# A change to a kernel

A Trainium2 kernel in raw Bass. Each change is traced through the code before it is run; then its result is given, and at the end why.

## The inputs

From the reference program:

~~~python
D_MODEL = 1024
BATCH = 1
SEQ = 1024
DEPTH = 2
GRID_W = 64
CTX_LEN = 256
ROPE_THETA = 10000.0
Q_BLOCK = 128
EPS = 1e-6
HALF_WIDTH = D_MODEL // 2
A_HEAD_DIM = 64
A_HEADS = HALF_WIDTH // A_HEAD_DIM
A_KV_HEADS = 2
A_WIDTH = A_HEADS * A_HEAD_DIM
A_KV_WIDTH = A_KV_HEADS * A_HEAD_DIM
B_HEAD_DIM = 128
B_HEADS = HALF_WIDTH // B_HEAD_DIM
B_WIDTH = B_HEADS * B_HEAD_DIM
B_CONV = 3
B_CHUNK = 128
IN_EVEN = A_WIDTH + 2 * A_KV_WIDTH + 4 * B_WIDTH + 4 * B_HEADS
MIX_EVEN = A_WIDTH + B_WIDTH
C_HEAD_DIM = 64
C_V_DIM = 2 * C_HEAD_DIM
C_HEADS = HALF_WIDTH // C_V_DIM
C_WIDTH = C_HEADS * C_V_DIM
D_HEADS = 4
D_Q_LORA = 256
D_KV_LORA = 128
D_NOPE = 64
D_ROPE = 32
D_V_DIM = HALF_WIDTH // D_HEADS
D_WIDTH = D_HEADS * D_V_DIM
IN_ODD = 3 * C_WIDTH + D_Q_LORA + D_KV_LORA + D_ROPE
MIX_ODD = C_WIDTH + D_WIDTH
N_EXPERTS = 32
N_GROUPS = 4
TOP_K = 2
D_EXPERT = 512
MOE_BLOCK = 128
kernel_name = "hybrid_gqa_mlstm_diffattn_mla_moe_prefix_dit"
~~~

The reference program's inputs, by name, type and shape:

~~~text
x: float32 [1, 1024, 1024]
c: float32 [1, 1024]
ctx: float32 [1, 256, 1024]
c_ctx: float32 [1024]
w_ada: float32 [2, 1024, 6144]
b_ada: float32 [2, 6144]
g_mix: float32 [2, 1024]
g_ffn: float32 [2, 1024]
e_w_in: float32 [1, 1024, 2832]
e_w_out: float32 [1, 1024, 1024]
e_g_q: float32 [1, 64]
e_g_k: float32 [1, 64]
e_conv_w: float32 [1, 3, 1024]
e_conv_b: float32 [1, 1024]
e_b_gates: float32 [1, 16]
e_g_h: float32 [1, 512]
o_w_in: float32 [1, 1024, 1952]
o_w_out: float32 [1, 1024, 1024]
o_g_qc: float32 [1, 64]
o_g_kc: float32 [1, 64]
o_lam: float32 [1, 4, 64]
o_g_sub: float32 [1, 128]
o_g_cq: float32 [1, 256]
o_w_uq: float32 [1, 256, 384]
o_g_ckv: float32 [1, 128]
o_w_ukv: float32 [1, 128, 768]
o_g_qd: float32 [1, 96]
o_g_kd: float32 [1, 96]
w_router: float32 [1024, 32]
b_router: float32 [32]
w1: float32 [2, 32, 1024, 512]
w3: float32 [2, 32, 1024, 512]
w2: float32 [2, 32, 512, 1024]
~~~

## The kernel

This version passes the check below. Parts that the changes do not touch are left out, as marked.

~~~python
import math
from contextlib import ExitStack
import numpy as np
import concourse.bass as bass
from concourse import mybir
F32 = mybir.dt.float32
I32 = mybir.dt.int32
U32 = mybir.dt.uint32
F32R = mybir.dt.float32r
ALU = mybir.AluOpType
ACT = mybir.ActivationFunctionType
AX = mybir.AxisListType
P = 128
# ... lines 14 to 16 left out
T = SEQ + CTX
NT, NTC = T // P, CTX // P
NTL = NT - NTC
# ... lines 20 to 32 left out
NE, NG, DE = 32, 4, 512
PER = NE // NG
HALF = P // 2
NPAIR = NE // 2
MAXB = 2 * T // HALF + NPAIR - 1
LISTW = MAXB + 1
RING = 16
PER_PAIR = 12
BIG = 1e30
class Count:
    def __init__(self, nc, name):
        self.sem, self.base, self.k = nc.alloc_semaphore(name), 0, 0
    def up(self, k=1):
        self.k += k
        return self.sem, k
# ... lines 48 to 53 left out
        self.base, self.k, self.per = self.start + i * per, 0, per
    def turned(self, turns):
        assert self.k == self.per, (self.k, self.per)
        self.base, self.k, self.start = self.start + turns * self.per, 0, None
# ... lines 58 to 91 left out
    layer, col = q // (NCHUNK // 2), q % (NCHUNK // 2) * 512
# ... lines 93 to 105 left out
        zT, qT = (ap[:, :, :].rearrange("p a t -> p (a t)") for ap in (L.zT, L.qT))
# ... lines 107 to 205 left out
    for first, second, op, at in ((cos, sin, ALU.subtract, 0), (sin, cos, ALU.add, 1)):
# ... lines 207 to 226 left out
    first = isinstance(i, int) and i == 0 and h == 0
# ... lines 228 to 237 left out
        S = Shared()
        qk = nc.alloc_sbuf_tensor("qk", [P, QK], F32)
        S.sq = nc.alloc_sbuf_tensor("sq", [P, QK], F32)
        S.nrm = nc.alloc_sbuf_tensor("nrm", [P, QK], F32)
        qkr = S.sq
        S.ra = nc.alloc_sbuf_tensor("ra", [P, AH + AKV, AD // 2], F32)
        S.rb = nc.alloc_sbuf_tensor("rb", [P, AH + AKV, AD // 2], F32)
        vo = nc.alloc_sbuf_tensor("vo", [P, 2 * BW], F32)
        S.ss = nc.alloc_sbuf_tensor("hn_ss", [P, 16], F32)
        S.r = nc.alloc_sbuf_tensor("hn_r", [P, 16], F32)
        S.s1 = nc.alloc_sbuf_tensor("hn_s1", [P, 16], F32)
        S.s2 = nc.alloc_sbuf_tensor("hn_s2", [P, 16], F32)
# ... lines 250 to 253 left out
        def s(name):
            return nc.alloc_semaphore("ep_" + name)
# ... lines 256 to 456 left out
    def s(name):
        return nc.alloc_semaphore("ml_" + name)
# ... lines 459 to 469 left out
        bc = arena[:, 0:4 * 2 * BH * P].rearrange("p (b n f) -> p b n f", b=4, n=2)
# ... lines 471 to 486 left out
        ps_c = nc.alloc_psum_tensor("ml_ps_c", [P, 2, 512], F32)
# ... lines 488 to 665 left out
                def own():
                    dve.wait_ge(*c.now())
# ... lines 668 to 804 left out
    tiles = list(range(NT))
# ... lines 806 to 836 left out
    def s(name):
        return nc.alloc_semaphore("ea_" + name)
# ... lines 839 to 960 left out
                def own():
                    dve.wait_ge(*c.now())
# ... lines 963 to 1016 left out
def mix_out(nc, g, A, layer, M, R):
    tag = f"mo{layer}_"
    HW = 512
    def s(name):
        return nc.alloc_semaphore(tag + name)
    tiles = [(tile0 + j, kind) for count, tile0, kind in M.sections for j in range(2 * count)]
    N = len(tiles)
# ... lines 1024 to 1027 left out
    NROW = 3 * len(kinds)
    NH = 1 if M.turned else 2
    with nc.cleanup_on_exit():
        w = nc.alloc_sbuf_tensor(tag + "w", [P, KD, D], F32)
        wr = nc.alloc_sbuf_tensor(tag + "wr", [P, KD, NE], F32)
        rows = nc.alloc_sbuf_tensor(tag + "rows", [P, NROW, D], F32)
# ... lines 1034 to 1036 left out
        f = nc.alloc_sbuf_tensor(tag + "f", [P, 2, D], F32)
        sq = nc.alloc_sbuf_tensor(tag + "sq", [P, 4, HW], F32)
        nh = N * M.heads
# ... lines 1040 to 1045 stand in the diff
        ps_r = nc.alloc_psum_tensor(tag + "ps_r", [P, 512], F32)
        c = Count(nc, tag + "dve_step")
        pc = Count(nc, tag + "pool_step")
# ... lines 1049 to 1056 left out
        r_done, lg_ready, lg_used = s("r_done"), s("lg_ready"), s("lg_used")
        ps_row = (ps_o[:, :], ps_c[:, :, :].rearrange("p a n -> p (a n)"))
        groups = [(0, 2)] + [(a, min(a + 4, N)) for a in range(2, N, 4)]
        with nc.Block() as block:
            @block.sync
            def _(sp):
                if M.gate is not None:
                    sp.dma_start(M.gate[:, 0:2, :], M.gate_rows[:, 0:2, :]).then_inc(gate_in[0], 16)
                for n in range(4):
                    if M.turned and n < 2:
                        for h in range(2):
                            at = h * HW // 2 + 2 * n * HALF
                            sp.dma_start(w[h * HALF:(h + 1) * HALF, 2 * n:2 * n + 2, :],
                                         M.w_out[at:at + 2 * HALF, :].rearrange("(k p) d -> p k d", p=HALF)).then_inc(w_in[n], 16)
                    else:
                        sp.dma_start(w[:, 2 * n:2 * n + 2, :], M.w_out[2 * n * P:(2 * n + 2) * P, :].rearrange("(k p) d -> p k d", p=P)).then_inc(w_in[n], 16)
                for n in range(4):
                    sp.dma_start(x[:, n, :], M.x_from(tiles[n][0])).then_inc(x_in[n], 16)
# ... lines 1075 to 1077 left out
                for n, (tile, kind) in enumerate(tiles):
# ... lines 1079 to 1081 left out
                    sp.dma_start(R.f_dram[tile * P:(tile + 1) * P, :], f[:, n % 2, :]).then_inc(f_st[n % 2], 16)
                    if n + 4 < N:
                        sp.wait_ge(x_st[n % 4], 16 * (n // 4 + 1))
                        sp.dma_start(x[:, n % 4, :], M.x_from(tiles[n + 4][0])).then_inc(x_in[n % 4], 16)
                for b in range(4):
                    sp.wait_ge(x_st[b], 16 * len(range(b, N, 4)))
                for b in range(2):
                    sp.wait_ge(f_st[b], 16 * len(range(b, N, 2)))
            @block.gpsimd
# ... lines 1091 to 1096 stand in the diff
                    r3 = r.rearrange("p (n d) -> p n d", n=M.heads)
                    own()
                    pool.tensor_tensor(r3, r3, rs[:, n * M.heads:(n + 1) * M.heads].unsqueeze(2).to_broadcast([P, M.heads, HW // M.heads]), ALU.mult).then_inc(*pc.up())
                    own()
                    last = pool.tensor_tensor(r3, r3, M.gain, ALU.mult)
                    if M.gate is not None:
# ... lines 1103 to 1106 left out
                        last = pool.tensor_tensor(r, r, M.gate[:, n, :], ALU.mult)
# ... lines 1108 to 1209 left out
            def _(dve):
                def own():
                    dve.wait_ge(*c.now())
                hd = HW // M.heads
                for a, b in groups:
                    own()
                    part, at = M.rows[:, tiles[a][0]:tiles[b - 1][0] + 1, :], slice(a * M.heads, b * M.heads)
                    dve.tensor_tensor(sq[:, 0:b - a, :], part, part, ALU.mult).then_inc(*c.up())
                    own()
                    dve.tensor_reduce(ss[:, at].rearrange("p (t n) -> p t n", t=b - a), sq[:, 0:b - a, :].rearrange("p t (n d) -> p t n d", d=hd),
                                      AX.X, ALU.add).then_inc(*c.up())
                    own()
                    dve.tensor_scalar(ss[:, at], ss[:, at], 1.0 / hd, EPS, ALU.mult, ALU.add).then_inc(*c.up())
# ... lines 1223 to 1231 stand in the diff
                    if n == 0:
                        dve.wait_ge(row_out, NROW)
                    if n > 1:
                        dve.wait_ge(f_st[h], 16 * (n // 2))
                        dve.wait_ge(f_done, 2 * (n - 1))
                    dve.tensor_tensor(f[:, h, :], ps_o[:, :], rows[:, base, :], ALU.mult).then_inc(o_free, 1)
# ... lines 1238 to 1247 left out
                    dve.tensor_tensor(f[:, h, :], f[:, h, :], rows[:, base + 2, :], ALU.add).then_inc(f_ready, 1)
# ... lines 1249 to 1252 left out
    M = Shared()
    M.sections = [(1, 0, 1), (NTL // 2, NTC, 0)]
    M.w_out = A["e_w_out"][0]
    M.x_rows = lambda t: g.x_dram[t * P:(t + 1) * P, :]
    M.x_from = lambda t: A["ctx"][0, t * P:(t + 1) * P, :] if t < NTC else A["x"][0, (t - NTC) * P:(t - NTC + 1) * P, :]
    M.heads, M.rows = BH, L.hb[:, :, :]
    M.gain = g.bc["e_g_h"].rearrange("p (n d) -> p n d", d=BD)
    M.gate = L.qT[:, :, :].rearrange("p a t -> p (a t)").rearrange("p (n d) -> p n d", d=BW)
    M.gate_rows = g.vo_dram[:, BW:2 * BW].rearrange("(t p) n -> p t n", p=P)
    M.room = L.zT[:, 4:8, :].rearrange("p a t -> p (a t)")
    M.turned = lambda t, k: L.catT[:, k, t * P:(t + 1) * P]
    M.halves = (None, lambda t: L.hb[:, t, :])
    return M
def odd_front(nc, g, A, L, R):
# ... lines 1267 to 1272 left out
    def s(name):
        return nc.alloc_semaphore("of_" + name)
    with nc.cleanup_on_exit():
# ... lines 1276 to 1295 left out
        ps_a = nc.alloc_psum_tensor("of_ps_a", [P, 2, 512], F32)
# ... lines 1297 to 1407 left out
                def up(n):
                    pe.wait_ge(zt_out, n + 1)
                    pe.wait_ge(out["l"], n + 1)
                    pe.wait_ge(out["k"], n + 1)
                    if n:
                        pe.wait_ge(lt_out, n)
                    else:
                        pe.wait_ge(up_in, 32)
                    if lat(n):
                        for k in range(2):
                            pe.matmul(ps_r[:, bank["l"], 0:QW], zT[:, k, :], wuq[:, k, :], start=k == 0, stop=k == 1)
                    for half, ps in enumerate((ps_r[:, bank["k"], 0:KV], ps_x[:, 0, 0:KV])):
                        mm = pe.matmul(ps, zT[:, 2, :], wukv[:, half * KV:(half + 1) * KV], start=True, stop=True)
                    mm.then_inc(u_done, 1)
# ... lines 1422 to 1553 left out
                def own():
                    dve.wait_ge(*c.now())
# ... lines 1556 to 1666 left out
    units = [(t, kind, i) for t in range(NTL) for kind, i in
             (("diff", 0), ("latent", 0), ("diff", 1), ("diff", 2), ("latent", 1), ("diff", 3))]
# ... lines 1669 to 1680 left out
    def s(name):
        return nc.alloc_semaphore("oa_" + name)
# ... lines 1683 to 1780 left out
                def own():
                    dve.wait_ge(*c.now())
# ... lines 1783 to 1832 left out
def odd_mix(g, A, L):
    M = Shared()
    M.sections = [(NTL // 2, 0, 0)]
    M.w_out = A["o_w_out"][0]
    M.x_rows = lambda t: g.x_dram[t * P + CTX:(t + 1) * P + CTX, :]
    M.x_from = M.x_rows
    M.heads, M.rows = CH, L.cat[:, :, 0:CW]
    M.gain = L.gain["o_g_sub"].unsqueeze(1).to_broadcast([P, CH, CV])
    M.gate = None
    M.room = L.room[:, :]
    M.turned = None
    M.halves = (lambda t: L.cat[:, t, 0:CW], lambda t: L.cat[:, t, CW:])
# ... lines 1845 to 1859 stand in the diff
    code_i, units_i = sb("code_i", NE, I32), sb("units_i", NE, I32)
    spread, spread2, col = sb("spread", P), sb("spread2", P), sb("col", 16)
    col_i = sb("col_i", 2, I32)
    rounds, first, index = sb("rounds", NPAIR), sb("first", NPAIR), sb("index", NPAIR)
    half, base = sb("half", NE), sb("base", NE)
    place, place_i, lo, hi = sb("place", 2 * nt), sb("place_i", 2 * nt, I32), sb("lo", 2 * nt, I32), sb("hi", 2 * nt, I32)
# ... lines 1866 to 1871 stand in the diff
    ps_b = R.ps_u[:, 1, :]
    ps_c = R.ps_y[:, 0, :]
    ps_d = R.ps_y[:, 1, :]
    ps_l = R.ps_l[:, :]
    c = Count(nc, tag + "dve_step")
# ... lines 1877 to 1891 stand in the diff
    def _(sp):
        sp.wait_ge(R.tabled, 1)
# ... lines 1894 to 1898 left out
    def _(pe):
        pe.wait_ge(assigned, 1)
        pe.matmul(ps_b[:, 0:n], g.ones, tmp[:, 0:n], start=True, stop=True).then_inc(counted, 1)
        pe.matmul(ps_a[:, 0:n], g.consts[:, 2 * P:3 * P], tmp[:, 0:n], start=True, stop=True).then_inc(counted, 1)
        pe.wait_ge(ranked, 1)
        pe.matmul(ps_c[:, 0:NE], spread[0:NE, :], choose[0:NE, :], start=True, stop=True).then_inc(sorted_, 1)
        pe.wait_ge(based, 1)
        pe.matmul(ps_d[:, 0:NE], spread2[0:NE, :], g.ident[0:NE, 0:NE], start=True, stop=True).then_inc(base_in, 1)
        for a in range(2 * nt):
            if a % PIECE == 0:
                pe.wait_ge(low_in, a // PIECE + 1)
            mm = pe.matmul(ps_l[:, 0:LISTW], low[:, a * P:(a + 1) * P], high[:, a * LISTW:(a + 1) * LISTW], start=a == 0, stop=a == 2 * nt - 1)
        mm.then_inc(list_mm, 1)
    @block.vector
    def _(dve):
# ... lines 1914 to 2071 stand in the diff
        own()
        for k in range(2):
            dve.tensor_tensor(R.gate[:, 0:nt, k], gs[:, k * nt:(k + 1) * nt], gs[:, 3 * nt:4 * nt], ALU.mult).then_inc(*c.up())
        dve.wait_ge(list_mm, 1)
        dve.tensor_copy(R.list[:, :], ps_l[:, 0:LISTW]).then_inc(R.listed, 1)
def experts_of(sp, R, pair):
    return [sp.value_load(R.perm[0:1, bass.ds(pair * 2 + h, 1)], min_val=0, max_val=NE - 1) for h in range(2)]
# ... lines 2079 to 2089 left out
def experts(nc, g, A, layer, R, block):
# ... lines 2091 to 2093 left out
    def s(name):
        return nc.alloc_semaphore(tag + name)
    idx = nc.alloc_sbuf_tensor(tag + "idx", [P, 1], I32)
    xg = nc.alloc_sbuf_tensor(tag + "xg", [P, D], F32)
# ... lines 2098 to 2108 left out
    idx_done, idx_seen, gathered, x_turned, x_act, x_dve = s("idx_done"), s("idx_seen"), s("gathered"), s("x_turned"), s("x_act"), s("x_dve")
# ... lines 2110 to 2115 left out
    def _(sp):
# ... lines 2117 to 2125 left out
            pair(0, u)
        with sp.Fori(1, NPAIR // TURN) as i:
            for u in range(TURN):
# ... lines 2129 to 2142 stand in the diff
            gather(nc.s_assert_within(gb + 1, 1, MAXB, skip_runtime_bounds_check_because="a round more than there are, which nothing reads"))
        pool.wait_ge(gathered, total * 16 + 16)
        pool.sem_inc(idx_seen, 1)
    @block.tensor
    def _(pe):
        pe.sem_inc(x_dve, 1)
        pe.sem_inc(y_act, 1)
        pe.sem_inc(y_dve, 1)
        def turn_x(gb, half):
            if half == 0:
                pe.wait_ge(gathered, gb * 16 + 16)
# ... lines 2154 to 2164 left out
        def round_of(i, u, gb, last):
# ... lines 2166 to 2174 left out
            for k in range(KD):
# ... lines 2176 to 2179 left out
                for h in range(2):
                    rows = slice(h * HALF, (h + 1) * HALF)
# ... lines 2182 to 2186 left out
            for f in range(2):
                for k in range(KD):
                    if k % 2 == 0 and f == 0:
                        take(4 + k // 2)
                    for h in range(2):
                        rows = slice(h * HALF, (h + 1) * HALF)
# ... lines 2193 to 2203 left out
            for k in range(4):
# ... lines 2205 to 2209 left out
                for half in range(2):
                    for h in range(2):
                        rows = slice(h * HALF, (h + 1) * HALF)
# ... lines 2213 to 2281 left out
def combine(nc, g, A, layer, M, R):
    tag = f"cb{layer}_"
    def s(name):
        return nc.alloc_semaphore(tag + name)
    with nc.cleanup_on_exit():
        kinds = sorted({sec[2] for sec in M.sections})
        rows = nc.alloc_sbuf_tensor(tag + "rows", [P, len(kinds), D], F32)
# ... lines 2289 to 2295 left out
        for count, tile0, kind in M.sections:
            pairs += [(tile0 + 2 * j, kind) for j in range(count)]
        with nc.Block() as block:
# ... lines 2299 to 2307 left out
            def _(pool):
                for n, (tile, kind) in enumerate(pairs):
                    for h in range(2):
# ... lines 2311 to 2313 left out
                        for k in range(2):
                            pool.indirect_dma_start(out=y[:, b, k, :], out_offset=None, in_=R.y_dram,
                                                    in_offset=bass.IndirectOffsetOnAxis(R.dest[:, 2 * (tile + h) + k:2 * (tile + h) + k + 1].bitcast(U32), 0)).then_inc(y_in[b], 16)
# ... lines 2317 to 2331 left out
                def own():
                    dve.wait_ge(*c.now())
# ... lines 2334 to 2350 left out
def ffn(nc, g, A, layer, M, R, nt, upto):
    with nc.cleanup_on_exit():
        with nc.cleanup_on_exit():
            R.list = nc.alloc_sbuf_tensor(f"list{layer}", [P, LISTW], I32)
            R.table = nc.alloc_sbuf_tensor(f"table{layer}", [P, NPAIR + 1], I32)
            R.perm = nc.alloc_sbuf_tensor(f"perm{layer}", [P, NE], I32)
            R.w = nc.alloc_sbuf_tensor(f"w_ring{layer}", [P, RING, 2, 1024], F32)
            R.w_in = [nc.alloc_semaphore(f"w_in{q}_{layer}") for q in range(RING)]
            R.ps_u = nc.alloc_psum_tensor(f"ps_u{layer}", [P, 2, 512], F32)
            R.ps_y = nc.alloc_psum_tensor(f"ps_y{layer}", [P, 2, 512], F32)
            R.ps_l = nc.alloc_psum_tensor(f"ps_l{layer}", [P, 512], F32)
            with nc.Block() as block:
                route(nc, g, A, layer, R, nt, block)
                experts(nc, g, A, layer, R, block)
            if upto in (5, 6):
                return
        if layer:
            combine(nc, g, A, layer, M, R)
def build(nc, A, out, upto=99, only=None):
    g = Shared()
    g.x_dram = nc.dram_tensor("x_stream", (T, D), F32, kind="Internal").ap()
    g.consts = nc.alloc_sbuf_tensor("consts_sb", [P, NCONST], F32)
    g.ident = g.consts[:, 0:P]
    g.ones = g.consts[:, P:2 * P]
    g.cols = nc.alloc_sbuf_tensor("cols", [P, COLS_B], F32)
    g.mod = nc.alloc_sbuf_tensor("mod", [P, 96, 2], F32)
    g.gain = nc.alloc_sbuf_tensor("gain", [P, 2, 2, KD, 2], F32)
    g.rope = nc.alloc_sbuf_tensor("rope_sb", [P, NT, 96], F32)
    g.gbc = nc.alloc_sbuf_tensor("gbc", [P, GB_N], F32)
    g.broadcasts = [(n, g.gbc[:, GB[n][0]:GB[n][0] + GB[n][1]]) for n in GB]
    g.bc = {n: g.gbc[:, GB[n][0]:GB[n][0] + GB[n][1]] for n in GB}
    g.vo_dram = nc.dram_tensor("vo_dram", (T, 2 * BW), F32, kind="Internal").ap()
    R = Shared()
    R.f_dram = nc.dram_tensor("f_dram", (T, D), F32, kind="Internal").ap()
    g.y_dram = R.y_dram = nc.dram_tensor("y_dram", (P * MAXB, D), F32, kind="Internal").ap()
    R.dest = nc.alloc_sbuf_tensor("dest", [P, 2 * NT], I32)
    R.gate = nc.alloc_sbuf_tensor("gate", [P, NT, 2], F32)
# ... lines 2388 to 2395 stand in the diff
        L.zT = nc.alloc_sbuf_tensor("zT", [P, 8, T], F32)
        L.cs = nc.alloc_sbuf_tensor("cs", [P, KD, 32], F32)
        L.ba = nc.alloc_sbuf_tensor("ba", [P, COLS_A], F32)
        L.pick = nc.alloc_sbuf_tensor("pick", [P, 2], F32)
        with nc.cleanup_on_exit():
# ... lines 2401 to 2406 left out
        if upto == 1:
            return
        L.hb = nc.alloc_sbuf_tensor("hb", [P, NT, BW], F32)
        if only is None or 2 in only:
            even_mlstm(nc, g, A, L)
        if upto == 2:
            return
        L.catT = L.zT[:, 0:4, :]
        even_attend(nc, g, A, L)
        if upto == 3:
            return
        M = even_mix(g, A, L)
# ... lines 2419 to 2427 stand in the diff
        L.gain = {n: L.go[:, GO[n][0]:GO[n][0] + GO[n][1]] for n in GO}
        L.neg_lam = nc.alloc_sbuf_tensor("neg_lam", [P, 1], F32)
        cat = nc.alloc_sbuf_tensor("cat1", [P, NTL * D], F32)
        L.cat = cat[:, :].rearrange("p (t d) -> p t d", d=D)
        L.scratch = cat[:, :]
        with nc.cleanup_on_exit():
            L.qcT = nc.alloc_sbuf_tensor("qcT", [P, CH, SEQ], F32)
            L.kcT = nc.alloc_sbuf_tensor("kcT", [P, CH, T], F32)
            L.qdT = nc.alloc_sbuf_tensor("qdT", [P, DH, SEQ], F32)
            L.kdT = nc.alloc_sbuf_tensor("kdT", [P, DH, T], F32)
            odd_front(nc, g, A, L, R)
            if upto in (11, 12):
# ... lines 2440 to 2445 left out
        L.room = nc.alloc_sbuf_tensor("room", [P, 5 * D], F32)
        M = odd_mix(g, A, L)
# ... lines 2448 to 2450 left out
    R.final = lambda t: out[0, t * P:(t + 1) * P, :]
    ffn(nc, g, A, 1, M, R, NTL, upto)
def places(vectors):
    at, out = 0, {}
    for name, width in vectors:
# ... lines 2456 to 2458 left out
GB, GB_N = places((("e_g_q", AD), ("e_g_k", AD), ("e_g_h", BW), ("e_b_gates", 4 * BH), ("b_router", NE)))
GO, GO_N = places((("o_g_qc", CD), ("o_g_kc", CD), ("o_g_sub", CV), ("o_g_cq", DQL), ("o_g_ckv", DKL), ("o_g_qd", DK),
                   ("o_g_kd", DK), ("o_lam", 4 * CD)))
NCONST = 6 * P
def constants():
# ... lines 2464 to 2466 left out
    consts = np.concatenate([np.eye(P, dtype=np.float32), np.ones((P, P), np.float32), upper, lower,
# ... lines 2468 to 2477 left out
    return consts, np.concatenate(rope, axis=1).astype(np.float32)
# ... lines 2479 to 2481 left out
def kernel(**inputs):
# ... lines 2483 to 2485 left out
    consts, rope = constants()
# ... lines 2487 to 2496 left out
~~~

## The check

Each version is built for the chip and then run in the instruction-level simulator with its race detector on. The run must end, and the outputs must be finite and agree with the reference within bounds. A version can fail by a data race, a semaphore race, a deadlock, NaN or inf, wrong values, a read of memory that it has not written, or a refusal by the build. The simulator fills memory that was never written with NaN and refuses most reads of bytes that still belong to an earlier tile.

## Change 1, to the kernel above

~~~diff
--- before.py
+++ after.py
@@ -1040,6 +1040,10 @@
         ss, rs, s1, s2 = (nc.alloc_sbuf_tensor(tag + n, [P, nh], F32) for n in ("ss", "rs", "s1", "s2"))
         xs = nc.alloc_sbuf_tensor(tag + "xs", [P, 2, 8], F32)
         lg = nc.alloc_sbuf_tensor(tag + "lg", [P, 2, NE], F32)
+        sel, sel2, key = (nc.alloc_sbuf_tensor(tag + n, [P, NE], F32) for n in ("sel", "sel2", "key"))
+        m1, m2, best = (nc.alloc_sbuf_tensor(tag + n, [P, NG], F32) for n in ("m1", "m2", "best"))
+        top, down = nc.alloc_sbuf_tensor(tag + "top", [P, 1], F32), nc.alloc_sbuf_tensor(tag + "down", [P, PER], F32)
+        down_in = s("down_in")
         ps_c = nc.alloc_psum_tensor(tag + "ps_c", [P, 2, 512], F32)
         ps_o = nc.alloc_psum_tensor(tag + "ps_o", [P, D], F32)
         ps_f = nc.alloc_psum_tensor(tag + "ps_f", [P, 2, 512], F32)
@@ -1091,6 +1095,7 @@
             def _(pool):
                 def own():
                     pool.wait_ge(*pc.now())
+                pool.iota(down[:, :], pattern=[[-1, PER]], base=PER, channel_multiplier=0, allow_small_or_imprecise_dtypes=True).then_inc(down_in, 1)
                 for n, (tile, kind) in enumerate(tiles):
                     pool.wait_ge(stats, 1 + sum(n >= a for a, _ in groups[1:]))
                     r = M.rows[:, tile, :]
@@ -1223,9 +1228,39 @@
                     rstd(dve, c, rs[:, at], ss[:, at], s1[:, at], s2[:, at])
                     own()
                     dve.sem_inc(stats, 1)
+                def first_of(src3, top, one3, width, groups):
+                    wide = [P, groups, width]
+                    own()
+                    dve.tensor_reduce(top, src3, AX.X, ALU.max).then_inc(*c.up())
+                    own()
+                    dve.tensor_tensor(one3, src3, top.unsqueeze(2).to_broadcast(wide), ALU.is_equal).then_inc(*c.up())
+                    own()
+                    key3 = key[:, 0:groups * width].rearrange("p (a e) -> p a e", e=width)
+                    dve.tensor_tensor(key3, one3, down[:, PER - width:PER].unsqueeze(1).to_broadcast(wide), ALU.mult).then_inc(*c.up())
+                    own()
+                    dve.tensor_reduce(best[:, 0:groups], key3, AX.X, ALU.max).then_inc(*c.up())
+                    own()
+                    dve.tensor_tensor(one3, key3, best[:, 0:groups].unsqueeze(2).to_broadcast(wide), ALU.is_equal).then_inc(*c.up())
                 def scores(n):
                     dve.wait_ge(lg_ready, n + 1)
+                    own()
                     dve.tensor_scalar(R.scores[:, tiles[n][0], :], lg[:, n % 2, :], 0.5, 0.5, ALU.mult, ALU.add).then_inc(lg_used, 1)
+                    dve.wait_ge(lg_used, n + 1)
+                    dve.tensor_tensor(sel[:, :], R.scores[:, tiles[n][0], :], g.bc["b_router"], ALU.add).then_inc(*c.up())
+                    if n == 0:
+                        dve.wait_ge(down_in, 1)
+                    ge = lambda ap: ap.rearrange("p (a e) -> p a e", e=PER)
+                    ones = [one[:, tiles[n][0] * NE:(tiles[n][0] + 1) * NE] for one in R.one]
+                    first_of(ge(sel[:, :]), m1[:, :], ge(ones[0]), PER, NG)
+                    own()
+                    dve.scalar_tensor_tensor(out=sel2[:, :], in0=ones[0], scalar=-BIG, in1=sel[:, :], op0=ALU.mult, op1=ALU.add).then_inc(*c.up())
+                    first_of(ge(sel2[:, :]), m2[:, :], ge(ones[1]), PER, NG)
+                    own()
+                    dve.tensor_tensor(m1[:, :], m1[:, :], m2[:, :], ALU.add).then_inc(*c.up())
+                    first_of(m1[:, :].unsqueeze(1), top[:, :], m2[:, :].unsqueeze(1), NG, 1)
+                    own()
+                    for one in ones:
+                        dve.tensor_tensor(ge(one), ge(one), m2[:, :].unsqueeze(2).to_broadcast([P, NG, PER]), ALU.mult).then_inc(*c.up())
                 for n, (tile, kind) in enumerate(tiles):
                     base, h = 3 * kinds.index(kind), n % 2
                     dve.wait_ge(o_done, n + 1)
@@ -1845,15 +1880,14 @@
     return M
 def route(nc, g, A, layer, R, nt, block):
     tag = f"rt{layer}_"
-    n, m = nt * NE, nt * NG
+    n = nt * NE
     PIECE = 5
     def s(name):
         return nc.alloc_semaphore(tag + name)
     def sb(name, cols, dt=F32):
         return nc.alloc_sbuf_tensor(tag + name, [P, cols], dt)
-    sel, one1, one2, key, tmp, gate_t = (sb(x, n) for x in ("sel", "one1", "one2", "key", "tmp", "gate_t"))
-    m1, m2, top, best = (sb(x, m) for x in ("m1", "m2", "top", "best"))
-    down = sb("down", PER)
+    sel, key, tmp, gate_t = (sb(x, n) for x in ("sel", "key", "tmp", "gate_t"))
+    one1, one2 = R.one
     gs = sb("gs", 4 * nt)
     count, ends, ones_e, number = sb("count", NE), sb("ends", NE), sb("ones_e", NE), sb("number", NE)
     code, diag, choose, units = sb("code", NE), sb("diag", NE), sb("choose", NE), sb("units", NE)
@@ -1866,6 +1900,7 @@
     lo_f, hi_f = sb("lo_f", 2 * nt), sb("hi_f", 2 * nt)
     rank_f, sixty_f = sb("rank_f", 2 * nt), sb("sixty_f", 2 * nt)
     tok, row_no = sb("tok", nt), sb("row_no", P)
+    keep = sb("keep", n)
     low = sb("low", 2 * nt * P)
     high = sb("high", 2 * nt * LISTW)
     ps_a = R.ps_u[:, 0, :]
@@ -1877,15 +1912,15 @@
     R.tabled, R.listed = s("tabled"), s("listed")
     consts, assigned, counted, ranked, sorted_, based, base_in, low_in, list_mm = (
         s("consts"), s("assigned"), s("counted"), s("ranked"), s("sorted"), s("based"), s("base_in"), s("low_in"), s("list_mm"))
-    def ge(ap):
-        return ap[:, 0:n].rearrange("p (a e) -> p a e", e=PER)
+    def et(ap):
+        return ap[:, 0:n].rearrange("p (e t) -> p t e", t=nt)
     def te(ap):
         return ap[:, 0:n].rearrange("p (t e) -> p t e", e=NE)
     def halves(ap):
         return ap[:, :].rearrange("p (n h) -> p n h", h=2)
     @block.gpsimd
     def _(pool):
-        for ap, pattern, base_at, step in ((down[:, :], [[-1, PER]], PER, 0), (index[:, :], [[1, NPAIR]], 0, 0), (number[:, :], [[1, NE]], 0, 0),
+        for ap, pattern, base_at, step in ((index[:, :], [[1, NPAIR]], 0, 0), (number[:, :], [[1, NE]], 0, 0),
                                            (halves(half), [[0, NPAIR], [HALF, 2]], 0, 0), (tok[:, :], [[P, nt]], 0, 1), (row_no[:, :], [[1, P]], 0, 0)):
             pool.iota(ap, pattern=pattern, base=base_at, channel_multiplier=step, allow_small_or_imprecise_dtypes=True).then_inc(consts, 1)
     @block.sync
@@ -1914,158 +1949,135 @@
         def own():
             dve.wait_ge(*c.now())
         dve.memset(ones_e[:, :], 1.0).then_inc(*c.up())
-        dve.tensor_tensor(te(sel), R.scores[:, 0:nt, :], g.bc["b_router"].unsqueeze(1).to_broadcast([P, nt, NE]), ALU.add).then_inc(*c.up())
-        dve.wait_ge(consts, 6)
-        def first_of(src3, top2, one3, count_, groups):
-            wide = [P, groups, count_]
+        dve.memset(keep[:, 0:n], 1.0).then_inc(*c.up())
+        own()
+        dve.memset(keep[:, 0:n].rearrange("p (e t) -> p e t", t=nt)[:, :, 0:1], 0.0).then_inc(*c.up())
+        dve.tensor_tensor(et(tmp), te(one1), te(one2), ALU.add).then_inc(assigned, 1)
+        dve.wait_ge(consts, 5)
+        dve.wait_ge(counted, 1)
+        dve.tensor_reduce(count[:, :], ps_b[:, 0:n].rearrange("p (e t) -> p e t", t=nt), AX.X, ALU.add).then_inc(*c.up())
+        own()
+        dve.scalar_tensor_tensor(out=code[:, :], in0=count[:, :], scalar=float(NE), in1=number[:, :], op0=ALU.mult, op1=ALU.add).then_inc(*c.up())
+        E_, rk, hf, tw, up_, at = (col[0:NE, k:k + 1] for k in range(6))
+        own()
+        dve.tensor_tensor(diag[0:NE, :], code[0:NE, :], g.ident[0:NE, 0:NE], ALU.mult).then_inc(*c.up())
+        own()
+        dve.tensor_reduce(E_, diag[0:NE, :], AX.X, ALU.add).then_inc(*c.up())
+        own()
+        dve.tensor_scalar(diag[0:NE, :], code[0:NE, :], E_, None, ALU.is_gt).then_inc(*c.up())
+        dve.tensor_scalar(spread[0:NE, :], g.ones[0:NE, :], E_, None, ALU.mult).then_inc(*c.up())
+        own()
+        dve.tensor_reduce(rk, diag[0:NE, :], AX.X, ALU.add).then_inc(*c.up())
+        own()
+        dve.tensor_copy(col_i[0:NE, 0:1], rk).then_inc(*c.up())
+        own()
+        dve.tensor_scalar(col_i[0:NE, 1:2], col_i[0:NE, 0:1], 1, None, ALU.bitwise_and).then_inc(*c.up())
+        own()
+        dve.tensor_copy(hf, col_i[0:NE, 1:2]).then_inc(*c.up())
+        own()
+        dve.tensor_tensor(tw, rk, hf, ALU.subtract).then_inc(*c.up())
+        own()
+        dve.tensor_scalar(up_, tw, -2.0, float(2 * NE - 2), ALU.mult, ALU.add).then_inc(*c.up())
+        dve.tensor_scalar(at, tw, 2.0, None, ALU.mult).then_inc(*c.up())
+        own()
+        dve.tensor_tensor(at, at, up_, ALU.min).then_inc(*c.up())
+        own()
+        dve.tensor_tensor(at, at, hf, ALU.add).then_inc(*c.up())
+        own()
+        dve.tensor_scalar(choose[0:NE, :], number[0:NE, :], at, None, ALU.is_equal).then_inc(*c.up())
+        own()
+        dve.sem_inc(ranked, 1)
+        dve.wait_ge(counted, 2)
+        dve.tensor_tensor(key[:, 0:n], ps_a[:, 0:n], tmp[:, 0:n], ALU.subtract).then_inc(*c.up())
+        dve.wait_ge(sorted_, 1)
+        dve.tensor_copy(code_i[:, :], ps_c[:, 0:NE]).then_inc(*c.up())
+        own()
+        dve.tensor_scalar(R.perm[:, :], code_i[:, :], NE - 1, None, ALU.bitwise_and).then_inc(*c.up())
+        dve.tensor_scalar(units_i[:, :], code_i[:, :], 5, None, ALU.logical_shift_right).then_inc(*c.up())
+        own()
+        dve.tensor_copy(units[:, :], units_i[:, :]).then_inc(*c.up())
+        own()
+        dve.tensor_scalar(units_i[:, :], units[:, :], float(HALF - 1), None, ALU.add).then_inc(*c.up())
+        own()
+        dve.tensor_scalar(units_i[:, :], units_i[:, :], 6, None, ALU.logical_shift_right).then_inc(*c.up())
+        own()
+        dve.tensor_copy(units[:, :], units_i[:, :]).then_inc(*c.up())
+        own()
+        dve.tensor_reduce(rounds[:, :], halves(units), AX.X, ALU.max).then_inc(*c.up())
+        own()
+        dve.tensor_scalar(rounds[:, :], rounds[:, :], 1.0, None, ALU.max).then_inc(*c.up())
+        own()
+        dve.tensor_tensor_scan(ends[:, 0:NPAIR], ones_e[:, 0:NPAIR], rounds[:, :], 0.0, ALU.mult, ALU.add).then_inc(*c.up())
+        own()
+        dve.tensor_tensor(first[:, :], ends[:, 0:NPAIR], rounds[:, :], ALU.subtract).then_inc(*c.up())
+        own()
+        dve.scalar_tensor_tensor(out=halves(base), in0=first[:, :].unsqueeze(2).to_broadcast([P, NPAIR, 2]),
+                                 scalar=float(P), in1=halves(half), op0=ALU.mult, op1=ALU.add).then_inc(*c.up())
+        own()
+        dve.tensor_tensor(diag[0:NE, :], choose[0:NE, :], base[0:NE, :], ALU.mult).then_inc(*c.up())
+        own()
+        dve.tensor_reduce(E_, diag[0:NE, :], AX.X, ALU.add).then_inc(*c.up())
+        own()
+        dve.tensor_scalar(spread2[0:NE, :], g.ones[0:NE, :], E_, None, ALU.mult).then_inc(based, 1)
+        dve.tensor_tensor(index[:, :], first[:, :], index[:, :], ALU.subtract).then_inc(*c.up())
+        own()
+        dve.scalar_tensor_tensor(out=index[:, :], in0=index[:, :], scalar=32.0, in1=rounds[:, :], op0=ALU.mult, op1=ALU.add).then_inc(*c.up())
+        own()
+        dve.tensor_scalar(R.table[:, 0:NPAIR], index[:, :], -1.0, None, ALU.add).then_inc(*c.up())
+        dve.tensor_copy(R.table[:, NPAIR:NPAIR + 1], ends[:, NPAIR - 1:NPAIR]).then_inc(*c.up())
+        own()
+        dve.sem_inc(R.tabled, 1)
+        dve.tensor_tensor(key[:, 0:n], key[:, 0:n], ps_b[:, 0:n], ALU.subtract).then_inc(*c.up())
+        dve.tensor_tensor_scan(sel[:, 0:n], keep[:, 0:n], ps_b[:, 0:n], 0.0, ALU.mult, ALU.add).then_inc(*c.up())
+        own()
+        dve.tensor_tensor(key[:, 0:n], key[:, 0:n], sel[:, 0:n], ALU.add).then_inc(*c.up())
+        dve.wait_ge(base_in, 1)
+        own()
+        dve.scalar_tensor_tensor(out=et(key), in0=ps_d[:, 0:NE].unsqueeze(1).to_broadcast([P, nt, NE]), scalar=2048.0, in1=et(key),
+                                 op0=ALU.mult, op1=ALU.add).then_inc(*c.up())
+        pl = place[:, :].rearrange("p (t k) -> p t k", k=2)
+        for k, one in enumerate((one1, one2)):
             own()
-            dve.tensor_reduce(top2, src3, AX.X, ALU.max).then_inc(*c.up())
+            dve.tensor_tensor(te(gate_t), te(one), et(key), ALU.mult).then_inc(*c.up())
             own()
-            dve.tensor_tensor(one3, src3, top2.unsqueeze(2).to_broadcast(wide), ALU.is_equal).then_inc(*c.up())
-            own()
-            key3 = key[:, 0:groups * count_].rearrange("p (a e) -> p a e", e=count_)
-            dve.tensor_tensor(key3, one3, down[:, PER - count_:PER].unsqueeze(1).to_broadcast(wide), ALU.mult).then_inc(*c.up())
-            own()
-            dve.tensor_reduce(best[:, 0:groups], key3, AX.X, ALU.max).then_inc(*c.up())
-            own()
-            dve.tensor_tensor(one3, key3, best[:, 0:groups].unsqueeze(2).to_broadcast(wide), ALU.is_equal).then_inc(*c.up())
-        first_of(ge(sel), m1[:, 0:m], ge(one1), PER, m)
-        own()
-        dve.scalar_tensor_tensor(out=tmp[:, 0:n], in0=one1[:, 0:n], scalar=-BIG, in1=sel[:, 0:n], op0=ALU.mult, op1=ALU.add).then_inc(*c.up())
-        first_of(ge(tmp), m2[:, 0:m], ge(one2), PER, m)
-        own()
-        dve.tensor_tensor(m1[:, 0:m], m1[:, 0:m], m2[:, 0:m], ALU.add).then_inc(*c.up())
-        first_of(m1[:, 0:m].rearrange("p (t g) -> p t g", g=NG), gs[:, 0:nt], m2[:, 0:m].rearrange("p (t g) -> p t g", g=NG), NG, nt)
-        for one in (one1, one2):
-            own()
-            dve.tensor_tensor(ge(one), ge(one), m2[:, 0:m].unsqueeze(2).to_broadcast([P, m, PER]), ALU.mult).then_inc(*c.up())
-        own()
-        dve.tensor_tensor(tmp[:, 0:n], one1[:, 0:n], one2[:, 0:n], ALU.add).then_inc(assigned, 1)
+            dve.tensor_reduce(pl[:, :, k], te(gate_t), AX.X, ALU.add).then_inc(*c.up())
+        own()
+        dve.tensor_copy(place_i[:, :], place[:, :]).then_inc(*c.up())
+        own()
+        dve.tensor_scalar(lo[:, :], place_i[:, :], 2047, None, ALU.bitwise_and).then_inc(*c.up())
+        dve.tensor_scalar(hi[:, :], place_i[:, :], 11, None, ALU.logical_shift_right).then_inc(*c.up())
+        own()
+        dve.tensor_copy(rank_f[:, :], lo[:, :]).then_inc(*c.up())
+        dve.tensor_scalar(lo[:, :], lo[:, :], 6, None, ALU.logical_shift_right).then_inc(*c.up())
+        dve.tensor_copy(hi_f[:, :], hi[:, :]).then_inc(*c.up())
+        own()
+        dve.tensor_copy(sixty_f[:, :], lo[:, :]).then_inc(*c.up())
+        dve.tensor_tensor(rank_f[:, :], rank_f[:, :], hi_f[:, :], ALU.add).then_inc(*c.up())
+        own()
+        dve.scalar_tensor_tensor(out=R.dest[:, 0:2 * nt], in0=sixty_f[:, :], scalar=float(HALF), in1=rank_f[:, :], op0=ALU.mult, op1=ALU.add).then_inc(*c.up())
+        own()
+        dve.tensor_scalar(lo[:, :], R.dest[:, 0:2 * nt], P - 1, None, ALU.bitwise_and).then_inc(*c.up())
+        dve.tensor_scalar(hi[:, :], R.dest[:, 0:2 * nt], 7, None, ALU.logical_shift_right).then_inc(*c.up())
+        own()
+        dve.tensor_copy(lo_f[:, :], lo[:, :]).then_inc(*c.up())
+        dve.tensor_copy(hi_f[:, :], hi[:, :]).then_inc(*c.up())
+        own()
+        h3 = high[:, :].rearrange("p (a b) -> p a b", b=LISTW)
+        dve.tensor_tensor(h3, row_no[:, 0:LISTW].unsqueeze(1).to_broadcast([P, 2 * nt, LISTW]), hi_f[:, :].unsqueeze(2).to_broadcast([P, 2 * nt, LISTW]), ALU.is_equal).then_inc(*c.up())
+        own()
+        h4 = high[:, :].rearrange("p (t b) -> p t b", b=2 * LISTW)
+        dve.tensor_tensor(h4, h4, tok[:, :].unsqueeze(2).to_broadcast([P, nt, 2 * LISTW]), ALU.mult).then_inc(*c.up())
+        own()
+        for a in range(0, 2 * nt, PIECE):
+            w = min(PIECE, 2 * nt - a)
+            dve.tensor_tensor(low[:, a * P:(a + w) * P].rearrange("p (a b) -> p a b", b=P), row_no[:, :].unsqueeze(1).to_broadcast([P, w, P]),
+                              lo_f[:, a:a + w].unsqueeze(2).to_broadcast([P, w, P]), ALU.is_equal).then_inc(low_in, 1)
         for k, one in enumerate((one1, one2)):
             own()
             dve.tensor_tensor(te(gate_t), te(one), R.scores[:, 0:nt, :], ALU.mult).then_inc(*c.up())
             own()
             dve.tensor_reduce(gs[:, k * nt:(k + 1) * nt], te(gate_t), AX.X, ALU.add).then_inc(*c.up())
-        dve.wait_ge(counted, 1)
-        dve.tensor_reduce(count[:, :], ps_b[:, 0:n].rearrange("p (t e) -> p e t", e=NE), AX.X, ALU.add).then_inc(*c.up())
-        own()
-        dve.scalar_tensor_tensor(out=code[:, :], in0=count[:, :], scalar=float(NE), in1=number[:, :], op0=ALU.mult, op1=ALU.add).then_inc(*c.up())
-        E_, rk, hf, tw, up_, at = (col[0:NE, k:k + 1] for k in range(6))
-        own()
-        dve.tensor_tensor(diag[0:NE, :], code[0:NE, :], g.ident[0:NE, 0:NE], ALU.mult).then_inc(*c.up())
-        own()
-        dve.tensor_reduce(E_, diag[0:NE, :], AX.X, ALU.add).then_inc(*c.up())
-        own()
-        dve.tensor_scalar(diag[0:NE, :], code[0:NE, :], E_, None, ALU.is_gt).then_inc(*c.up())
-        dve.tensor_scalar(spread[0:NE, :], g.ones[0:NE, :], E_, None, ALU.mult).then_inc(*c.up())
-        own()
-        dve.tensor_reduce(rk, diag[0:NE, :], AX.X, ALU.add).then_inc(*c.up())
-        own()
-        dve.tensor_copy(col_i[0:NE, 0:1], rk).then_inc(*c.up())
-        own()
-        dve.tensor_scalar(col_i[0:NE, 1:2], col_i[0:NE, 0:1], 1, None, ALU.bitwise_and).then_inc(*c.up())
-        own()
-        dve.tensor_copy(hf, col_i[0:NE, 1:2]).then_inc(*c.up())
-        own()
-        dve.tensor_tensor(tw, rk, hf, ALU.subtract).then_inc(*c.up())
-        own()
-        dve.tensor_scalar(up_, tw, -2.0, float(2 * NE - 2), ALU.mult, ALU.add).then_inc(*c.up())
-        dve.tensor_scalar(at, tw, 2.0, None, ALU.mult).then_inc(*c.up())
-        own()
-        dve.tensor_tensor(at, at, up_, ALU.min).then_inc(*c.up())
-        own()
-        dve.tensor_tensor(at, at, hf, ALU.add).then_inc(*c.up())
-        own()
-        dve.tensor_scalar(choose[0:NE, :], number[0:NE, :], at, None, ALU.is_equal).then_inc(*c.up())
-        own()
-        dve.sem_inc(ranked, 1)
-        dve.wait_ge(counted, 2)
-        dve.tensor_tensor(key[:, 0:n], ps_a[:, 0:n], tmp[:, 0:n], ALU.subtract).then_inc(*c.up())
-        dve.memset(sel[:, 0:NE], 0.0).then_inc(*c.up())
-        dve.wait_ge(sorted_, 1)
-        dve.tensor_copy(code_i[:, :], ps_c[:, 0:NE]).then_inc(*c.up())
-        own()
-        dve.tensor_scalar(R.perm[:, :], code_i[:, :], NE - 1, None, ALU.bitwise_and).then_inc(*c.up())
-        dve.tensor_scalar(units_i[:, :], code_i[:, :], 5, None, ALU.logical_shift_right).then_inc(*c.up())
-        own()
-        dve.tensor_copy(units[:, :], units_i[:, :]).then_inc(*c.up())
-        own()
-        dve.tensor_scalar(units_i[:, :], units[:, :], float(HALF - 1), None, ALU.add).then_inc(*c.up())
-        own()
-        dve.tensor_scalar(units_i[:, :], units_i[:, :], 6, None, ALU.logical_shift_right).then_inc(*c.up())
-        own()
-        dve.tensor_copy(units[:, :], units_i[:, :]).then_inc(*c.up())
-        own()
-        dve.tensor_reduce(rounds[:, :], halves(units), AX.X, ALU.max).then_inc(*c.up())
-        own()
-        dve.tensor_scalar(rounds[:, :], rounds[:, :], 1.0, None, ALU.max).then_inc(*c.up())
-        own()
-        dve.tensor_tensor_scan(ends[:, 0:NPAIR], ones_e[:, 0:NPAIR], rounds[:, :], 0.0, ALU.mult, ALU.add).then_inc(*c.up())
-        own()
-        dve.tensor_tensor(first[:, :], ends[:, 0:NPAIR], rounds[:, :], ALU.subtract).then_inc(*c.up())
-        own()
-        dve.scalar_tensor_tensor(out=halves(base), in0=first[:, :].unsqueeze(2).to_broadcast([P, NPAIR, 2]),
-                                 scalar=float(P), in1=halves(half), op0=ALU.mult, op1=ALU.add).then_inc(*c.up())
-        own()
-        dve.tensor_tensor(diag[0:NE, :], choose[0:NE, :], base[0:NE, :], ALU.mult).then_inc(*c.up())
-        own()
-        dve.tensor_reduce(E_, diag[0:NE, :], AX.X, ALU.add).then_inc(*c.up())
-        own()
-        dve.tensor_scalar(spread2[0:NE, :], g.ones[0:NE, :], E_, None, ALU.mult).then_inc(based, 1)
-        dve.tensor_tensor(index[:, :], first[:, :], index[:, :], ALU.subtract).then_inc(*c.up())
-        own()
-        dve.scalar_tensor_tensor(out=index[:, :], in0=index[:, :], scalar=32.0, in1=rounds[:, :], op0=ALU.mult, op1=ALU.add).then_inc(*c.up())
-        own()
-        dve.tensor_scalar(R.table[:, 0:NPAIR], index[:, :], -1.0, None, ALU.add).then_inc(*c.up())
-        dve.tensor_copy(R.table[:, NPAIR:NPAIR + 1], ends[:, NPAIR - 1:NPAIR]).then_inc(*c.up())
-        own()
-        dve.sem_inc(R.tabled, 1)
-        for t in range(1, nt):
-            own()
-            dve.tensor_tensor(sel[:, t * NE:(t + 1) * NE], sel[:, (t - 1) * NE:t * NE], ps_b[:, (t - 1) * NE:t * NE], ALU.add).then_inc(*c.up())
-        own()
-        dve.tensor_tensor(key[:, 0:n], key[:, 0:n], sel[:, 0:n], ALU.add).then_inc(*c.up())
-        dve.wait_ge(base_in, 1)
-        own()
-        dve.scalar_tensor_tensor(out=te(key), in0=ps_d[:, 0:NE].unsqueeze(1).to_broadcast([P, nt, NE]), scalar=2048.0, in1=te(key),
-                                 op0=ALU.mult, op1=ALU.add).then_inc(*c.up())
-        pl = place[:, :].rearrange("p (t k) -> p t k", k=2)
-        for k, one in enumerate((one1, one2)):
-            own()
-            dve.tensor_tensor(te(one), te(one), te(key), ALU.mult).then_inc(*c.up())
-            own()
-            dve.tensor_reduce(pl[:, :, k], te(one), AX.X, ALU.add).then_inc(*c.up())
-        own()
-        dve.tensor_copy(place_i[:, :], place[:, :]).then_inc(*c.up())
-        own()
-        dve.tensor_scalar(lo[:, :], place_i[:, :], 2047, None, ALU.bitwise_and).then_inc(*c.up())
-        dve.tensor_scalar(hi[:, :], place_i[:, :], 11, None, ALU.logical_shift_right).then_inc(*c.up())
-        own()
-        dve.tensor_copy(rank_f[:, :], lo[:, :]).then_inc(*c.up())
-        dve.tensor_scalar(lo[:, :], lo[:, :], 6, None, ALU.logical_shift_right).then_inc(*c.up())
-        dve.tensor_copy(hi_f[:, :], hi[:, :]).then_inc(*c.up())
-        own()
-        dve.tensor_copy(sixty_f[:, :], lo[:, :]).then_inc(*c.up())
-        dve.tensor_tensor(rank_f[:, :], rank_f[:, :], hi_f[:, :], ALU.add).then_inc(*c.up())
-        own()
-        dve.scalar_tensor_tensor(out=R.dest[:, 0:2 * nt], in0=sixty_f[:, :], scalar=float(HALF), in1=rank_f[:, :], op0=ALU.mult, op1=ALU.add).then_inc(*c.up())
-        own()
-        dve.tensor_scalar(lo[:, :], R.dest[:, 0:2 * nt], P - 1, None, ALU.bitwise_and).then_inc(*c.up())
-        dve.tensor_scalar(hi[:, :], R.dest[:, 0:2 * nt], 7, None, ALU.logical_shift_right).then_inc(*c.up())
-        own()
-        dve.tensor_copy(lo_f[:, :], lo[:, :]).then_inc(*c.up())
-        dve.tensor_copy(hi_f[:, :], hi[:, :]).then_inc(*c.up())
-        own()
-        h3 = high[:, :].rearrange("p (a b) -> p a b", b=LISTW)
-        dve.tensor_tensor(h3, row_no[:, 0:LISTW].unsqueeze(1).to_broadcast([P, 2 * nt, LISTW]), hi_f[:, :].unsqueeze(2).to_broadcast([P, 2 * nt, LISTW]), ALU.is_equal).then_inc(*c.up())
-        own()
-        h4 = high[:, :].rearrange("p (t b) -> p t b", b=2 * LISTW)
-        dve.tensor_tensor(h4, h4, tok[:, :].unsqueeze(2).to_broadcast([P, nt, 2 * LISTW]), ALU.mult).then_inc(*c.up())
-        own()
-        for a in range(0, 2 * nt, PIECE):
-            w = min(PIECE, 2 * nt - a)
-            dve.tensor_tensor(low[:, a * P:(a + w) * P].rearrange("p (a b) -> p a b", b=P), row_no[:, :].unsqueeze(1).to_broadcast([P, w, P]),
-                              lo_f[:, a:a + w].unsqueeze(2).to_broadcast([P, w, P]), ALU.is_equal).then_inc(low_in, 1)
+        own()
         dve.tensor_tensor(gs[:, 2 * nt:3 * nt], gs[:, 0:nt], gs[:, nt:2 * nt], ALU.add).then_inc(*c.up())
         own()
         dve.reciprocal(gs[:, 3 * nt:4 * nt], gs[:, 2 * nt:3 * nt]).then_inc(*c.up())
@@ -2129,14 +2141,19 @@
                 pair(i, u)
     @block.gpsimd
     def _(pool):
-        def gather(gb):
+        def gather(gb, rows=None):
+            if rows is not None:
+                pool.sem_inc(idx_done, 1)
+                pool.indirect_dma_start(out=xg[:, :], out_offset=None, in_=R.f_dram,
+                                        in_offset=bass.IndirectOffsetOnAxis(rows, 0)).then_inc(gathered, 16)
+                return
             pool.tensor_copy(idx[:, 0:1], R.list[:, bass.ds(gb, 1)]).then_inc(idx_done, 1)
             pool.wait_ge(idx_done, gb + 1)
             pool.sem_inc(idx_seen, 1)
             pool.indirect_dma_start(out=xg[:, :], out_offset=None, in_=R.f_dram,
                                     in_offset=bass.IndirectOffsetOnAxis(idx[:, 0:1].bitcast(U32), 0)).then_inc(gathered, 16)
         pool.wait_ge(R.listed, 1)
-        gather(0)
+        gather(0, R.list[:, 0:1].bitcast(U32))
         total = total_rounds(pool)
         with pool.Fori(0, total) as gb:
             pool.wait_ge(x_turned, gb * 2 + 2)
@@ -2388,8 +2405,20 @@
     g.v_dram = nc.dram_tensor("v_dram", (T, CW + DH * DV), F32, kind="Internal").ap()
     R.scores = nc.alloc_sbuf_tensor("scores", [P, NT, NE], F32)
     with nc.cleanup_on_exit():
+        base = nc.alloc_sbuf_tensor("base", [P, 4 * T], F32)
+        R.one = [base[:, k * NT * NE:(k + 1) * NT * NE] for k in range(2)]
+        even_layer(nc, g, A, R, base, upto, only)
+        if upto < 5:
+            return
+        ffn(nc, g, A, 0, None, R, NT, upto)
+    if upto in (5, 6, 7):
+        return
+    R.one = [g.gbc[:, k * NTL * NE:(k + 1) * NTL * NE] for k in range(2)]
+    odd_layer(nc, g, A, out, R, upto)
+def even_layer(nc, g, A, R, base, upto, only):
+    with nc.cleanup_on_exit():
         L = Shared()
-        L.qT = nc.alloc_sbuf_tensor("qT", [P, 4, T], F32)
+        L.qT = base[:, :].rearrange("p (n t) -> p n t", n=4)
         L.kT = nc.alloc_sbuf_tensor("kT", [P, T], F32)
         L.v = nc.alloc_sbuf_tensor("v", [P, NT, AKW], F32)
         L.gates = nc.alloc_sbuf_tensor("gates", [P, NT, 4 * BH], F32)
@@ -2419,9 +2448,7 @@
         mix_out(nc, g, A, 0, M, R)
         if upto == 4:
             return
-    ffn(nc, g, A, 0, M, R, NT, upto)
-    if upto in (5, 6, 7):
-        return
+def odd_layer(nc, g, A, out, R, upto):
     with nc.cleanup_on_exit():
         L = Shared()
         L.go = nc.alloc_sbuf_tensor("go", [P, GO_N], F32)
~~~

### Trace

1. Hunks in order.
 - `mix_out` buffers: `sel`, `sel2`, `key` [P,32], `m1`, `m2`, `best` [P,4], `top` [P,1], `down` [P,8], semaphore `down_in`.
 - gpsimd: one iota into `down`.
 - vector: `first_of` is added, and `scores(n)` now does the top-2 choice per tile into `R.one`.
 - `route` buffers: `one1, one2 = R.one`, `keep` added, group buffers and `down` dropped. `ge` becomes `et`, and one iota is gone.
 - `route` vector body: `tmp` and `key` are expert-major, a scan replaces the prefix loop, `wait_ge(consts, 5)` replaces 6, and the gate sums move to the end.
 - `experts`: the first gather takes its offsets from `R.list` directly.
 - `build`: `base` [P,5120] outlives the even layer, `L.qT` is a view of it, `R.one` lies in `base` and then in `g.gbc`. `even_layer` and `odd_layer` are split off.

2. Pool iota. The values of `down` are 8,7,...,1. It increments `down_in`, and `scores(0)` waits `down_in >= 1` before the first `first_of`. The earlier `sel` add does not read `down`. Pool's `pc` count is untouched, since the iota does not use it.

3. `scores(0)` by hand. `own()` drains earlier counted steps. `tensor_scalar` writes `R.scores` tile 0 and raises `lg_used` to 1. Is the following read of `R.scores` ordered? `dve.wait_ge(lg_used, n + 1)` closes it: 1 for n=0, 5 for n=4, 10 for n=9. Each printed increment is followed by its own wait. The `sel` add then overwrites bytes last read in the previous call, which the opening `own()` has covered.

4. `first_of` shapes. First call: src [P,4,8], top [P,4], `key` 32 wide, `best` 4 wide. Third call: src [P,1,4], top [P,1], one3 = `m2` [P,1,4], and `down[:, 4:8]` = 4,3,2,1. Every step is preceded by `own()`. Both `key` and `best` are reused only after such a wait. The two last multiplies touch different halves of `R.one` after one `own()`. The next call's opening `own()`, or the end of the block, covers them. Ties resolve to the largest `down` value, hence the first entry, as in the removed code.

5. Does `R.one` collide with the gate in `base` in layer 0? NT=10, so `one1` is columns 0:320 and `one2` is 320:640. `M.gate` is ten tiles of 512 in the same bytes. `scores(0)` writes 0:32 and 320:352, inside gate tile 0. `scores(5)` writes up to 512. `scores(6)` writes 512:544, inside gate tile 1, and `scores(9)` ends at 640. Gate tile n is read by pool at `pool.tensor_tensor(r, r, M.gate[:, n, :], ALU.mult)`. Tile n's logits derive from that product through the PE, and `dve.wait_ge(lg_ready, n + 1)` follows. Pool takes tiles in order with `own()`, so gate 0 is read before `scores(0)` and gate 1 long before `scores(6)`. The intermediate handoffs are left out; the data dependence itself requires them.

6. Layer 1 home. `GB_N` = 64+64+512+16+32 = 688. The two halves take 0:256 and 256:512, with NTL=8. `b_router` stands at 656:688, untouched, and `scores` still reads it. The overwritten vectors are `e_g_q`, `e_g_k` and part of `e_g_h`, named for the even layer; `odd_mix` takes its gain from `L.gain`.

7. Coverage for `route`. Tiles in layer 0 are 0,1 then 2..9; in layer 1, 0..7. `R.one` slices use `tiles[n][0]`, so 320 or 256 columns are filled if `scores` runs for all n, as `R.scores` already needs. The calls stand in left-out lines. Block end separates writer and reader.

8. Is `consts` = 5 right? Remaining iotas are `index`, `number`, `halves(half)`, `tok`, `row_no`: five increments. Everything that reads them comes after the wait.

9. Layout. `et(tmp)` writes column e*nt+t. The PE multiplies columns independently, so `ps_a` and `ps_b` come out expert-major at 320 columns, under 512. `count` reads `"p (e t) -> p e t"` and reduces t, which matches. `key = ps_a - tmp` reads `tmp` after `counted >= 2`, which follows `assigned`.

10. Scan. State = `keep`*state + `ps_b`. `keep` is 1 except 0 at t=0 of each expert: the second memset follows an `own()`. For one expert with counts c0,c1,c2 the scan gives c0, c0+c1, c0+c1+c2. `key` first loses `ps_b`, so adding it yields prefixes 0, c0, c0+c1. Values reach at most 1280, exact in fp32. The Trainium skill on PSUM allows a VectorE instruction one tensor input from PSUM; here only `ps_b` is there, and `keep` is in SBUF. `key` and `sel` are then joined after `own()`.

11. Do experts' matmuls overwrite `ps_b` during the scan, since `R.tabled` rises earlier? The PE queue first passes `pe.wait_ge(low_in, ...)` for the list matmuls. `low_in` is raised by DVE after the scan and the `ps_d` read, each drained by `own()`. Experts' use of `R.ps_u` also needs `gathered`, after `R.listed`. That closes it.

12. Places and gates. `te(gate_t) = te(one) * et(key)` no longer destroys the one-hots, so the later gate sums still find 0/1. Each rewrite of `gate_t` follows `own()`. Maximum place near 2048*7040 stays below 2^24. The gate loop follows the `low` pieces: 4 increments for 20 columns, 4 for 16. `gs` sums are drained before the add and the reciprocal.

13. First gather. `pool.wait_ge(R.listed, 1)`, then `sem_inc(idx_done, 1)`, then the DMA with `R.list[:, 0:1]`. The offset form matches `R.dest[:, ...].bitcast(U32)` in `combine`. In the loop, gather(1) raises `idx_done` to 2 and waits gb+1 = 2. `idx` is not read by gather 0. `idx_seen` ends one lower, total+1 instead of total+2. Does anything wait on it? The printed uses are increments placed right behind waits, the last one at the end of the pool program, where it serves only to carry the wait. A waiter in left-out lines cannot be excluded.

14. Names. `ffn(..., 0, None, ...)` uses `M` only under `if layer`. `odd_layer` defines its own `M`, and `out`, `R`, `upto` are passed. AP slicing of `R.one` and of `L.qT` as a view is ordinary.

15. Space during `ffn` 0, bytes per partition. Printed globals are 3072+768+256+3840+2752+80+80+1280 = 12128, plus `cols`. `base` 20480. Ring 131072. List, table, perm 420. `route`: four n-wide buffers 5120, `keep` 1280, `low` 10240, `high` 4480, the rest 4176, so 25296. `idx` and `xg` 4100. Sum 193496 against about 212992 (208 KiB), leaving 19496 for `cols` and the unprinted expert buffers. The total cannot be formed.

16. Weighing. No ordering, layout or count fault turned up. The riskiest new access is `R.one` over the gate bytes in `base`, closed by `dve.wait_ge(lg_ready, n + 1)`. The residual risks are a build refusal for space in `ffn` 0 and an unseen wait on `idx_seen`. The forecast is a pass.

Verdict before the run: it passes the check (chance of passing: 77 in 100).

### Result

The version passed the check. It also gave the right result on a Trainium2 chip.

## Why change 1 passed

A near version failed with a data race:

~~~text
RaceCondition: Single-core race (core 0)
WRITE(gbc) without proper synchronization with prior op READ(gbc) which is Pool instruction #144, but this WRITE is only synchronized with Pool instructions through #122.
Prior Instruction I-6921 :  PL TensorTensor wait:S[mo0_pool_step]>=25 out=[dt.float32@hb_set+4096:[[5120, 128], [1, 512]]] in=[dt.float32@hb_set+4096:[[5120, 128], [1, 512]], dt.float32@gbc_set+128:[[688, 128], [1, 512]]] op=AluOpType.mult  update:S[mo0_pool_step]++1
[cut]
~~~

From that version to this one:

~~~diff
--- before.py
+++ after.py
@@ -2405,8 +2405,19 @@
     g.v_dram = nc.dram_tensor("v_dram", (T, CW + DH * DV), F32, kind="Internal").ap()
     R.scores = nc.alloc_sbuf_tensor("scores", [P, NT, NE], F32)
-    R.one = [g.gbc[:, k * NT * NE:(k + 1) * NT * NE] for k in range(2)]
+    with nc.cleanup_on_exit():
+        base = nc.alloc_sbuf_tensor("base", [P, 4 * T], F32)
+        R.one = [base[:, k * NT * NE:(k + 1) * NT * NE] for k in range(2)]
+        even_layer(nc, g, A, R, base, upto, only)
+        if upto < 5:
+            return
+        ffn(nc, g, A, 0, None, R, NT, upto)
+    if upto in (5, 6, 7):
+        return
+    R.one = [g.gbc[:, k * NTL * NE:(k + 1) * NTL * NE] for k in range(2)]
+    odd_layer(nc, g, A, out, R, upto)
+def even_layer(nc, g, A, R, base, upto, only):
     with nc.cleanup_on_exit():
         L = Shared()
-        L.qT = nc.alloc_sbuf_tensor("qT", [P, 4, T], F32)
+        L.qT = base[:, :].rearrange("p (n t) -> p n t", n=4)
         L.kT = nc.alloc_sbuf_tensor("kT", [P, T], F32)
         L.v = nc.alloc_sbuf_tensor("v", [P, NT, AKW], F32)
@@ -2438,7 +2449,5 @@
         if upto == 4:
             return
-    ffn(nc, g, A, 0, M, R, NT, upto)
-    if upto in (5, 6, 7):
-        return
+def odd_layer(nc, g, A, out, R, upto):
     with nc.cleanup_on_exit():
         L = Shared()
~~~

The easiest place to break is where `scores(n)` stores its one-hots, now written inside the tile loop while Pool still works on later tiles. In layer 0 `R.one` lies in `base`. Columns 0:512 are gate tile 0 and 512:640 are part of gate tile 1. In the printed lines each gate tile is read once, by `pool.tensor_tensor(r, r, M.gate[:, n, :], ALU.mult)`. `dve.wait_ge(lg_ready, n + 1)` follows through the data chain, whose middle lines are left out.

The near version had `R.one = [g.gbc[:, k * NT * NE:(k + 1) * NT * NE] for k in range(2)]`, columns 0:640. `e_g_h` is `gbc` 128:640, and `M.gain` reads it again for every tile. The message's read is `gbc_set+128`, 512 wide, with `hb_set+4096`, which is tile 8. The write was ordered only through Pool #122, not #144. The writer is cut from the message. The version that passed differs in where `R.one` and `L.qT` lie, and only `R.one` lay in `gbc`, so the writer is a one-hot write of `scores`; which tile's call it was is not shown. The wait for a tile's logits need not cover all later tiles' gain reads.

Layer 1 may use `gbc` 0:512, because `odd_mix` takes `M.gain` from `L.gain`, and `b_router` at 656:688 stays clear. The rule, that a write needs ordering behind every earlier read of the same bytes, comes from the message.

The trace in hindsight. The forecast was right. Step 5 decided it by mapping `R.one` onto gate tiles 0 and 1 and ordering the writes behind their reads. Step 6 added that layer 1's gain lies outside `gbc`. The trace did not remark that a per-tile gain read would make `gbc` unsafe in layer 0, which is the near version's fault. The pass settles the open space total of step 15 and the possible unseen `idx_seen` waiter of step 13. Steps 5, 7, 13 and 15 leaned on left-out lines: the handoffs, the `scores` calls, other waiters and unprinted buffers.

To carry over. When results move into a per-tile loop and borrow another buffer's bytes, list every read of those bytes by later tiles. A wait for this tile's data covers a slice that was read on the way to that data, for this tile or an earlier one, but not all reads of a vector that every tile reads again.
